# A change to a kernel

A Trainium2 kernel in Tile. Each change is traced through the code before it is run; then its result is given, and at the end why.

## The inputs

From the reference program:

~~~python
D_MODEL = 1024
BATCH = 1
SEQ = 512
DEPTH = 2
GRID_W = 64
CTX_LEN = 256
N_MIXERS = 3
N_A_LAYERS = (DEPTH + 2) // N_MIXERS
N_B_LAYERS = (DEPTH + 1) // N_MIXERS
N_C_LAYERS = DEPTH // N_MIXERS
BLOCK = 128
WINDOW = 128
BAND = BLOCK + 2 * WINDOW
A_HEAD_DIM = 64
A_HEADS = D_MODEL // A_HEAD_DIM
A_KV_HEADS = A_HEADS // 4
A_GROUP = A_HEADS // A_KV_HEADS
A_Q_DIM = A_HEADS * A_HEAD_DIM
A_KV_DIM = A_KV_HEADS * A_HEAD_DIM
A_QKV_DIM = A_Q_DIM + 2 * A_KV_DIM
CHUNK = 128
B_WIDTH = D_MODEL
B_GROUPS = 8
B_GROUP_W = B_WIDTH // B_GROUPS
C_HEAD_DIM = 128
C_HEADS = D_MODEL // C_HEAD_DIM
C_KV_HEADS = C_HEADS // 2
C_GROUP = C_HEADS // C_KV_HEADS
C_Q_DIM = C_HEADS * C_HEAD_DIM
C_KV_DIM = C_KV_HEADS * C_HEAD_DIM
C_QKV_DIM = C_Q_DIM + 2 * C_KV_DIM
FFN_HIDDEN = int(math.ceil(8 * D_MODEL / 3 / 256)) * 256
ROPE_THETA = 10000.0
RMS_EPS = 1e-6
LN_EPS = 1e-5
NEG_INF = -1e30
kernel_name = 'hybrid_interleaved_dit_prefix_ctx'
_drawn_inputs = setup_inputs
def setup_inputs(seed: int = 0) -> dict:
    key = jax.random.key(seed)
    ks = jax.random.split(key, 24)
    def nrm(k, shape, scale):
        return jax.random.normal(k, shape, jnp.float32) * scale
    d = D_MODEL
    return {
        'x': nrm(ks[0], (BATCH, SEQ, d), 1.0),
        'c': nrm(ks[1], (BATCH, d), 1.0),
        'ctx': nrm(ks[2], (BATCH, CTX_LEN, d), 1.0),
        'c_ctx': nrm(ks[3], (d,), 1.0),
        'ada_w': nrm(ks[4], (DEPTH, d, 6 * d), 0.5 * d ** -0.5),
        'ada_b': nrm(ks[5], (DEPTH, 6 * d), 0.01),
        'norm_g': 1.0 + nrm(ks[6], (DEPTH, 4, d), 0.01),
        'ffn_w_in': nrm(ks[7], (DEPTH, d, 2 * FFN_HIDDEN), d ** -0.5),
        'ffn_w_out': nrm(ks[8], (DEPTH, FFN_HIDDEN, d), FFN_HIDDEN ** -0.5),
        'a_w_qkv': nrm(ks[9], (N_A_LAYERS, d, A_QKV_DIM), d ** -0.5),
        'a_w_o': nrm(ks[10], (N_A_LAYERS, A_Q_DIM, d), A_Q_DIM ** -0.5),
        'a_sink': nrm(ks[11], (N_A_LAYERS, A_HEADS), 0.5),
        'b_w_in': nrm(ks[12], (N_B_LAYERS, d, 2 * B_WIDTH), d ** -0.5),
        'b_b_in': nrm(ks[13], (N_B_LAYERS, 2 * B_WIDTH), 0.01),
        'b_ln_g': 1.0 + nrm(ks[14], (N_B_LAYERS, B_WIDTH), 0.01),
        'b_ln_b': nrm(ks[15], (N_B_LAYERS, B_WIDTH), 0.01),
        'b_w_s': nrm(ks[16], (N_B_LAYERS, B_GROUPS, CHUNK, CHUNK), CHUNK ** -0.5),
        'b_b_s': 1.0 + nrm(ks[17], (N_B_LAYERS, B_GROUPS, CHUNK), 0.02),
        'b_w_o': nrm(ks[18], (N_B_LAYERS, B_WIDTH, d), B_WIDTH ** -0.5),
        'c_w_qkv': nrm(ks[19], (N_C_LAYERS, d, C_QKV_DIM), d ** -0.5),
        'c_w_o': nrm(ks[20], (N_C_LAYERS, C_Q_DIM, d), C_Q_DIM ** -0.5),
        'c_q_g': 1.0 + nrm(ks[21], (N_C_LAYERS, C_HEAD_DIM), 0.01),
        'c_k_g': 1.0 + nrm(ks[22], (N_C_LAYERS, C_HEAD_DIM), 0.01),
    }
def setup_inputs(seed=0):
    import zlib
    import numpy as np
    out = dict(_drawn_inputs(seed))
    spreads = {}
    factors = {'norm_g': 6.111,
     'a_sink': 8.0,
     'b_b_in': 44.381,
     'b_ln_g': 64.0,
     'b_ln_b': 64.0,
     'b_b_s': 55.801}
    for name, (base, spread) in spreads.items():
        noise = np.random.default_rng([zlib.crc32(name.encode()), seed]).standard_normal(out[name].shape)
        drawn = base * np.exp(spread * noise) if base else spread * noise
        out[name] = jnp.asarray(drawn.astype(out[name].dtype))
    for name, factor in factors.items():
        out[name] = (out[name] * factor).astype(out[name].dtype)
    return out
~~~

## The kernel

This version passes the check below. Parts that the changes do not touch are left out, as marked.

~~~python
from contextlib import ExitStack
import concourse.bass as bass
import concourse.tile as tile
from concourse import mybir
from concourse._compat import with_exitstack
F32 = mybir.dt.float32
F32R = mybir.dt.float32r
BF16 = mybir.dt.bfloat16
AF = mybir.ActivationFunctionType
ALU = mybir.AluOpType
AX = mybir.AxisListType
P = 128
D = 1024
KC = D // P
SEQ = 512
NT = SEQ // P
CTX = 256
NCT = CTX // P
HEADS = 16
KVH = 4
GRP = HEADS // KVH
HD = 64
FF = 2816
NFF = FF // P
G8 = 8
RMS_EPS = 1e-6
LN_EPS = 1e-5
NEG = -1e30
NKEY = SEQ + CTX
@with_exitstack
def backbone_kernel(ctx: ExitStack, tc: tile.TileContext, a, out):
    nc = tc.nc
    PSUM = bass.MemoryType.PSUM
    def pool(name, bufs=1, **kw):
        return tc.tile_pool(name=name, bufs=bufs, reuse_waits="tile", **kw)
    base = ctx.enter_context(pool("base"))
    def dma(dst, src):
        nc.sync.dma_start(out=dst, in_=src)
    def split(hi, lo, src):
        nc.scalar.copy(out=hi, in_=src)
        nc.vector.tensor_tensor(out=lo, in0=src, in1=hi.bitcast(F32), op=ALU.subtract)
    def small(k, name):
        return base.tile([P, k], F32, name=name, tag="small", bufs=12)
    mhalf = base.tile([P, 1], F32, name="mhalf")
    nc.vector.memset(mhalf, -0.5)
    def rstd_of(ms, eps, name):
        r = small(1, name)
        nc.vector.tensor_scalar(out=r, in0=ms, scalar1=eps, scalar2=None, op0=ALU.add)
        nc.gpsimd.tensor_tensor(out=r, in0=r, in1=mhalf, op=ALU.pow)
        return r
    def mean_square(src, name, bias=None):
        ms = small(1, name)
        junk = base.tile([P, D], BF16, name="junk", tag="junk", bufs=1)
        nc.scalar.activation(out=junk, in_=src, func=AF.Square, scale=1.0 / 32.0, accum_out=ms,
                             **({} if bias is None else {"bias": bias}))
        return ms
    def vec(name, cols=D):
        return base.tile([P, cols], F32, name=name, tag="vec", bufs=6)
# ... lines 59 to 65 stand in the diff
        def __init__(self, srcs):
            self.srcs, self.raws, self.parts = srcs, {}, {}
            self.n_raw = self.n_split = 0
        def _fetch(self, upto):
            while self.n_raw < min(upto, len(self.srcs)):
                t = raw("w_raw")
                dma(t, self.srcs[self.n_raw])
                self.raws[self.n_raw] = t
                self.n_raw += 1
        def ahead(self, i, n=2):
            while self.n_split < min(i + n, len(self.srcs)):
                u = self.n_split
                self._fetch(u + 1)
                t, got = self.raws.pop(u), []
                for h in range(2):
                    hi = base.tile([P, D], F32R, name="w_hi", tag="w_hi", bufs=4)
                    lo = base.tile([P, D], F32R, name="w_lo", tag="w_lo", bufs=4)
                    split(hi, lo, t[:, h * D:(h + 1) * D])
                    got.append((hi, lo))
                self.parts[u] = got
                self.n_split += 1
            if n == 2:
                self._fetch(i + 3)
        def get(self, i, n=2):
# ... lines 90 to 101 stand in the diff
    dma(ident, a["ident"])
    cols = base.tile([P, 3 * KC], F32, name="cols")
# ... lines 104 to 110 stand in the diff
    ones32 = small(1, "ones32")
    nc.vector.memset(ones32, 1.0)
    nc.scalar.copy(out=ones, in_=ones32.to_broadcast([P, P]))
    nsink = base.tile([P, HEADS], F32, name="nsink")
# ... lines 115 to 176 stand in the diff
                return
    attn = pool("attn")
    attn_p = attn.__enter__()
# ... lines 180 to 189 stand in the diff
    psA_p = psA.__enter__()
    def slotA(name):
# ... lines 192 to 392 stand in the diff
            nc.vector.tensor_tensor_reduce(out=s, in0=s, in1=msk, scale=1.0, scalar=-3.0e38,
# ... lines 394 to 400 stand in the diff
        nc.vector.tensor_tensor(out=st[:, 0:4], in0=st[:, 4:8], in1=sinks[:, g * GRP:(g + 1) * GRP], op=ALU.add)
        nc.scalar.activation(out=st[:, 12:16], in_=st[:, 0:4], func=AF.Exp)
        nc.vector.tensor_tensor(out=st[:, 8:12], in0=st[:, 8:12], in1=st[:, 12:16], op=ALU.add)
        nc.vector.reciprocal(out=st[:, 12:16], in_=st[:, 8:12])
        for j in range(GRP):
            nc.gpsimd.tensor_scalar(out=probs[j][:, 0:n], in0=probs[j][:, 0:n], scalar1=st[:, 12 + j:13 + j],
                                    scalar2=1.0, op0=ALU.mult, op1=ALU.mult)
        return kt, probs
    def values(t, g, kt, probs):
# ... lines 410 to 416 stand in the diff
            hi, lo = pt[:, 0:512], pt[:, 512:1024]
            split(hi, lo, ps)
# ... lines 419 to 447 stand in the diff
    def chain(t, ps, G, nxt):
        r = rstd_of(mean_square(ps, "msy"), RMS_EPS, "ry")
        tmp = big("tmp")
        nc.vector.scalar_tensor_tensor(out=tmp[:, 0:D], in0=ps, scalar=r, in1=G, op0=ALU.mult, op1=ALU.mult)
        nc.vector.tensor_tensor(out=x[:, t, :], in0=x[:, t, :], in1=tmp[:, 0:D], op=ALU.add)
        if nxt is None:
            dma(out[t], x[:, t, :])
            return
        S, B, H = nxt
# ... lines 457 to 491 stand in the diff
        return st
    def new_h():
        return hb.tile([P, 2 * KC, SEQ], F32R, name="H", tag="H", bufs=1)
    def ffn(layer, H, nxt_of, bg=None):
        with pool(f"ffn{layer}") as fp:
            act = fp.tile([P, NFF, SEQ], F32, name="act")
            def unit(ps, parts, c0, c1):
                for z in range(2):
                    dst = ps[:, z * 512 + c0:z * 512 + c1]
                    for k in range(KC):
                        hi, lo = (p[:, (k % 4) * 256 + z * P:(k % 4) * 256 + (z + 1) * P] for p in parts[k // 4])
# ... lines 503 to 511 left out
            for c in range(0, SEQ, 256):
                for n in range(2):
                    unit(p0[n], w0[n], c, c + 256)
            for n in range(2):
                gated(n, p0[n])
            for n in range(2, NFF):
                ps = slot("f")
# ... lines 519 to 543 stand in the diff
    rows = [vec("brow0")] + [gp.tile([P, D], F32, name=f"row{i}", tag="rows", bufs=2) for i in range(2)]
    for i in range(3):
        dma(rows[i], a["brow"][i].partition_broadcast(P))
    bs = vec("bs")
    dma(bs, a["bs"].partition_broadcast(P))
    bu = base.tile([P, KC], F32, name="bu")
    dma(bu, a["bu"])
    wraw = raw("ws_raw")
    dma(wraw[:, 0:D], a["ws"])
    whi = gp.tile([P, D], F32R, name="ws_hi")
    wlo = gp.tile([P, D], F32R, name="ws_lo")
# ... lines 555 to 558 left out
    parts = [ws.get(GM0), ws.get(GM0 + 1)]
# ... lines 560 to 564 left out
    parts = [ws.get(GM0 + 2), ws.get(GM0 + 3)]
    for t in range(NT):
# ... lines 567 to 570 left out
        tmp = big("vtmp")
        v, w = tmp[:, 0:D], tmp[:, D:]
        nc.vector.tensor_tensor(out=v, in0=v_ps[t], in1=rows[0], op=ALU.add)
        s = small(1, "vsum")
        nc.scalar.activation(out=w, in_=v, func=AF.Gelu, accum_out=s)
        mu = small(2, "mu")
        nc.vector.tensor_scalar(out=mu[:, 0:1], in0=s, scalar1=1.0 / D, scalar2=None, op0=ALU.mult)
        nc.vector.tensor_scalar(out=mu[:, 1:2], in0=s, scalar1=-1.0 / D / 32.0, scalar2=None, op0=ALU.mult)
        r = rstd_of(mean_square(w, "var", bias=mu[:, 1:2]), LN_EPS, "rv")
        nc.vector.tensor_scalar(out=v, in0=w, scalar1=mu[:, 0:1], scalar2=r, op0=ALU.subtract, op1=ALU.mult)
# ... lines 581 to 587 stand in the diff
        for n in range(NT):
            dst = ps[:, n * P:(n + 1) * P]
            c = slice(g * P, (g + 1) * P)
# ... lines 591 to 597 stand in the diff
        nc.vector.tensor_tensor(out=uT, in0=uT, in1=m, op=ALU.mult)
    uTs = {}
    for u in range(4):
        parts = ws.get(GM0 + 4 + u)
        ps = slot("u")
        for z in range(2):
            g = 2 * u + z
            dst = ps[:, z * 512:(z + 1) * 512]
            for k in range(KC):
                hi, lo = (p[:, (k % 4) * 256 + z * P:(k % 4) * 256 + (z + 1) * P] for p in parts[k // 4])
                nc.tensor.matmul(dst, hi, H[:, k, :], start=k == 0, stop=False)
                nc.tensor.matmul(dst, hi, H[:, KC + k, :], start=False, stop=False)
                nc.tensor.matmul(dst, lo, H[:, k, :], start=False, stop=k == KC - 1)
            uT = gp.tile([P, SEQ], F32, name="uT", tag="uT", bufs=8)
            nc.scalar.activation(out=uT, in_=dst, func=AF.Gelu, bias=bu[:, g:g + 1])
            uTs[g] = uT
# ... lines 614 to 628 stand in the diff
    cont = np.ascontiguousarray
    def rows(w):
        return w.reshape(-1, 2, P, D).transpose(0, 2, 1, 3).reshape(-1, P, 2 * D)
    def pair_cols(wa, wb):
        n = wa.shape[1] // P
        s = np.stack([wa.reshape(KC, P, n, P), wb.reshape(KC, P, n, P)], axis=3)
        return s.transpose(2, 1, 0, 3, 4).reshape(n, P, 2 * D)
# ... lines 636 to 652 stand in the diff
    o["cols"] = cont(np.concatenate([col(g["ada_b"][0, :D]), col(g["ada_b"][0, D:2 * D]), col(g["norm_g"][0, 0])], axis=1))
    o["cc"] = cont(np.concatenate([col(g["c"][0]), col(g["c_ctx"])], axis=1))
    o["x"] = cont(g["x"].reshape(NT, P, D))
    o["ctx"] = cont(g["ctx"].reshape(NCT, P, D))
    o["norm_g"] = cont(g["norm_g"])
    o["sink"] = cont(g["a_sink"][0])
    o["brow"] = cont(np.stack([g["b_b_in"][0, D:], g["b_ln_g"][0], g["b_ln_b"][0]]))
# ... lines 660 to 664 left out
    prev = np.where(i[None, :] >= i[:, None], 0.0, NEG).astype(np.float32)
    nxt = np.where(i[None, :] <= i[:, None], 0.0, NEG).astype(np.float32)
# ... lines 667 to 672 left out
    cos = np.cos(ang.astype(np.float64)).astype(np.float32)
    sin = np.sin(ang.astype(np.float64)).astype(np.float32)
# ... lines 675 to 688 left out
~~~

## The check

Each version is built for the chip and then run in the instruction-level simulator with its race detector on. The run must end, and the outputs must be finite and agree with the reference within bounds. A version can fail by a data race, a semaphore race, a deadlock, NaN or inf, wrong values, a read of memory that it has not written, or a refusal by the build. The simulator fills memory that was never written with NaN and refuses most reads of bytes that still belong to an earlier tile. Tile gives a tile its slot at its first write; tiles of one tag take their slots in the order in which the code first writes them, while other ready work may be reordered; a deadlock over slots is found when the kernel is built. The race detector takes semaphore waits and drains, with what follows from them, as order. Queue order serves between TensorE's matmuls and transposes, except in the row-tile case below; on another engine it does not order a compute instruction's write after an earlier compute instruction's read, whatever the distance. It also counts as data races, when nothing orders them, two engines on one PSUM bank and 32-partition quadrant, reads included; two matmuls from different row tiles of one tiling mode into one bank and quadrant; and two Pool instructions in which different Q7 cores both read or both write the same 16 partitions, the cores being counted from each operand's start partition. A wait on an engine's compute instruction covers its earlier compute instructions. Most reads of SBUF or PSUM bytes last written under another tensor's name are refused, padding included.

## Change 1, to the kernel above

~~~diff
--- before.py
+++ after.py
@@ -59,7 +59,7 @@
     def big(name):
         return base.tile([P, 2 * D], F32, name=name, tag="big", bufs=2)
     def stage(name):
-        return base.tile([P, D], F32R, name=name, tag="stg", bufs=3)
+        return base.tile([P, D], F32R, name=name, tag="stg", bufs=4)
     def raw(name):
         return base.tile([P, 2 * D], F32, name=name, tag="raw", bufs=2)
     class Stream:
@@ -90,12 +90,28 @@
             self.ahead(i, n)
             return self.parts[i]
     W = a["w"]
+    W = a["w"]
+    QKV0, NQ = 0, 6
     QKV0, NQ = 0, 6
     WO0 = NQ
+    WO0 = NQ
+    F1 = [WO0 + 4, WO0 + 4 + 33 + 12]
     F1 = [WO0 + 4, WO0 + 4 + 33 + 12]
     F2 = [F1[0] + 22, F1[1] + 22]
+    F2 = [F1[0] + 22, F1[1] + 22]
+    GM0 = F2[0] + 11
     GM0 = F2[0] + 11
     ws = Stream([W[u] for u in range(F2[1] + 11)])
+    ws = Stream([W[u] for u in range(F2[1] + 11)])
+    def mm3(dst, lh, ll, rh, rl, first, last):
+        nc.tensor.matmul(dst, lh, rh, start=first, stop=False)
+        nc.tensor.matmul(dst, lh, rl, start=False, stop=False)
+        nc.tensor.matmul(dst, ll, rh, start=False, stop=last)
+    def mm_a(ps, lh, ll, whi, wlo, first, last):
+        for i, (l, w) in enumerate(((lh, whi), (lh, wlo), (ll, whi))):
+            for n in range(2):
+                nc.tensor.matmul(ps[:, n * 512:(n + 1) * 512], l, w[:, n * 512:(n + 1) * 512],
+                                 start=first and i == 0, stop=last and i == 2)
     cc = base.tile([P, 2 * KC], F32, name="cc")
     dma(cc, a["cc"])
     ident = base.tile([P, P], F32, name="ident")
@@ -104,7 +120,6 @@
     dma(cols, a["cols"])
     sinks = base.tile([P, HEADS], F32, name="sinks")
     dma(sinks, a["sink"].partition_broadcast(P))
-    x = base.tile([P, NT, D], F32, name="x")
     sc = base.tile([P, 2 * KC], F32, name="sc")
     nc.scalar.activation(out=sc, in_=cc, func=AF.Silu)
     ones = base.tile([P, P], F32R, name="ones")
@@ -115,62 +130,51 @@
     nc.vector.tensor_scalar(out=nsink, in0=sinks, scalar1=-1.0, scalar2=None, op0=ALU.mult)
     sc1 = base.tile([P, KC], F32, name="sc1")
     nc.vector.tensor_scalar(out=sc1, in0=cols[:, KC:2 * KC], scalar1=1.0, scalar2=None, op0=ALU.add)
-    def ada_pair(layer, pair, psp, tag, finish):
-        acc = [vec("acc0"), vec("acc1")]
-        for h in range(2):
-            nc.gpsimd.memset(acc[h], 0.0)
-            dma(acc[h][0:1, :], a["ada_b"][layer, pair][:, h * D:(h + 1) * D])
-        yield
-        for k in range(KC):
-            t = raw("ada_raw")
-            dma(t, a["ada"][layer, pair, k])
-            for h in range(2):
-                nc.vector.scalar_tensor_tensor(out=acc[h], in0=t[:, h * D:(h + 1) * D], scalar=sc[:, k:k + 1],
-                                               in1=acc[h], op0=ALU.mult, op1=ALU.add)
-            yield
-        for h in range(2):
-            hi, lo = stage("acc_hi"), stage("acc_lo")
-            split(hi, lo, acc[h])
-            ps = psp.tile([P, D], F32, name="ada_ps", tag=tag)
-            for part in (hi, lo):
-                for n in range(2):
-                    nc.tensor.matmul(ps[:, n * 512:(n + 1) * 512], ones, part[:, n * 512:(n + 1) * 512],
-                                     start=part is hi, stop=part is lo)
-            finish(h, ps)
-            yield
-    def norm_row(layer, j):
-        t = vec("norm_row")
+    V = {}
+    def norm_row(layer, j, name):
+        t = vec(name)
         dma(t, a["norm_g"][layer, j].partition_broadcast(P))
         return t
-    def shift_vec(ps, name):
-        t = vec(name)
-        nc.scalar.copy(out=t, in_=ps)
-        return t
-    def scale_vec(ps, layer, j, name):
-        g = norm_row(layer, j)
-        nc.vector.scalar_tensor_tensor(out=g, in0=ps, scalar=1.0, in1=g, op0=ALU.add, op1=ALU.mult)
-        return g
-    def gate_vec(ps, layer, j, name):
-        g = norm_row(layer, j)
-        nc.vector.tensor_tensor(out=g, in0=ps, in1=g, op=ALU.mult)
-        return g
-    V = {}
-    def ada_finish(layer, pair):
-        def f(h, ps):
-            s = 2 * pair + h
-            if s == 0:
-                V[layer, "Bm"] = shift_vec(ps, "Bm")
-            elif s == 1:
-                V[layer, "Sm"] = scale_vec(ps, layer, 0, "Sm")
-            elif s == 2:
-                V[layer, "Gm"] = gate_vec(ps, layer, 1, "Gm")
-            elif s == 3:
-                V[layer, "Bf"] = shift_vec(ps, "Bf")
-            elif s == 4:
-                V[layer, "Sf"] = scale_vec(ps, layer, 2, "Sf")
+    def ada_section(layer, s, bank, on_pool=False):
+        acc = vec("acc")
+        nc.gpsimd.memset(acc, 0.0)
+        dma(acc[0:1, :], a["ada_b"][layer, s])
+        yield
+        for u in range(KC // 2):
+            t = raw("ada_raw")
+            dma(t, a["ada"][layer, s, u])
+            for h in range(2):
+                w, f = t[:, h * D:(h + 1) * D], sc[:, 2 * u + h:2 * u + h + 1]
+                if on_pool:
+                    for c in range(0, D, 512):
+                        wc, ac = w[:, c:c + 512], acc[:, c:c + 512]
+                        nc.gpsimd.tensor_scalar(out=wc, in0=wc, scalar1=f, scalar2=1.0, op0=ALU.mult, op1=ALU.mult)
+                        nc.gpsimd.tensor_tensor(out=ac, in0=ac, in1=wc, op=ALU.add)
+                else:
+                    nc.vector.scalar_tensor_tensor(out=acc, in0=w, scalar=f, in1=acc, op0=ALU.mult, op1=ALU.add)
+                yield
+        hi, lo = stage("acc_hi"), stage("acc_lo")
+        split(hi, lo, acc)
+        if s in (0, 3):
+            row = vec("shift")
+        else:
+            row = norm_row(layer, {1: 0, 2: 1, 4: 2, 5: 3}[s], "gain")
+        for c in range(0, D, 512):
+            ps = bank("ada_ps")[:, 0:512]
+            nc.tensor.matmul(ps, ones, hi[:, c:c + 512], start=True, stop=False)
+            nc.tensor.matmul(ps, ones, lo[:, c:c + 512], start=False, stop=True)
+            r = row[:, c:c + 512]
+            if s in (0, 3):
+                nc.scalar.copy(out=r, in_=ps)
+            elif s in (1, 4):
+                nc.vector.scalar_tensor_tensor(out=r, in0=ps, scalar=1.0, in1=r, op0=ALU.add, op1=ALU.mult)
             else:
-                V[layer, "Gf"] = gate_vec(ps, layer, 3, "Gf")
-        return f
+                nc.vector.tensor_tensor(out=r, in0=ps, in1=r, op=ALU.mult)
+            yield
+        V[layer, s] = row
+    def ada(layer, sections, bank, on_pool=()):
+        for s in sections:
+            yield from ada_section(layer, s, bank, s in on_pool)
     def run(bg, n=1):
         for _ in range(n):
             if next(bg, "end") == "end":
@@ -180,10 +184,8 @@
     khi = attn_p.tile([P, KVH, NKEY], F32R, name="khi")
     klo = attn_p.tile([P, KVH, NKEY], F32R, name="klo")
     vhl = attn_p.tile([P, NT + NCT, KVH, 2 * HD], F32R, name="vhl")
-    hbA = pool("hbA")
-    hbA_p = hbA.__enter__()
-    HA = hbA_p.tile([P, 2 * KC, SEQ], F32R, name="HA")
-    rope = hbA_p.tile([P, NT, 96], F32, name="rope")
+    HA = attn_p.tile([P, 2 * KC, SEQ], F32R, name="HA")
+    rope = attn_p.tile([P, NT, 96], F32, name="rope")
     first = pool("first")
     first_p = first.__enter__()
     psA = pool("psA", bufs=4, space=PSUM)
@@ -192,201 +194,176 @@
         return psA_p.tile([P, D], F32, name=name, tag="b2")
     xnT = [vec(f"xnT{i}") for i in range(4)]
     cnT = [vec(f"cnT{i}") for i in range(2)]
-    for t in range(NT):
-        dma(x[:, t, :], a["x"][t])
+    def ada0_fetch(k):
+        t = (raw if k % 2 else big)("ada0")
+        dma(t, a["ada0"][k])
+        return t
+    ada0 = {0: ada0_fetch(0)}
+    xin = []
+    for t in range(NT + NCT):
+        xn = base.tile([P, D], F32, name="xn", tag="stg", bufs=4)
+        dma(xn, a["x"][t] if t < NT else a["ctx"][t - NT])
+        xin.append(xn)
+        if t == 1:
+            ada0[1] = ada0_fetch(1)
     dma(rope, a["rope"])
-    craw = big("ctx_raw")
-    for t in range(NCT):
-        dma(craw[:, t * D:(t + 1) * D], a["ctx"][t])
     for t in range(NT + NCT):
-        src = x[:, t, :] if t < NT else craw[:, (t - NT) * D:(t - NT + 1) * D]
-        r = rstd_of(mean_square(src, "ms0"), RMS_EPS, "r0")
-        xn = base.tile([P, D], F32, name="xn", tag="stg", bufs=3)
-        nc.vector.tensor_scalar(out=xn, in0=src, scalar1=r, scalar2=None, op0=ALU.mult)
+        xn = xin[t]
+        r = rstd_of(mean_square(xn, "ms0"), RMS_EPS, "r0")
+        nc.vector.tensor_scalar(out=xn, in0=xn, scalar1=r, scalar2=None, op0=ALU.mult)
         ps = slotA("xT")
         for k in range(KC):
             nc.tensor.transpose(ps[:, k * P:(k + 1) * P], xn[:, k * P:(k + 1) * P], ident)
-        if t < NT:
-            for q in range(4):
-                d = xnT[q].rearrange("p (k s) -> p k s", k=2)[:, :, t * P:(t + 1) * P]
-                s = ps[:, q * 256:(q + 1) * 256].rearrange("p (k s) -> p k s", k=2)
-                if q % 2:
-                    nc.vector.tensor_copy(out=d, in_=s)
+        kk = 2 if t < NT else 4
+        c0 = (t if t < NT else t - NT) * P
+        for q, dst in enumerate(xnT if t < NT else cnT):
+            nc.scalar.copy(out=dst.rearrange("p (k s) -> p k s", k=kk)[:, :, c0:c0 + P],
+                           in_=ps[:, q * kk * P:(q + 1) * kk * P].rearrange("p (k s) -> p k s", k=kk))
+    def columns(acc, k, name):
+        ps = slotA(name)
+        for j in range(2):
+            nc.tensor.transpose(ps[:, j * P:(j + 1) * P], acc[:, j * P:(j + 1) * P], ident)
+        red, sb = small(2, "red"), small(2, "sb")
+        nc.vector.tensor_reduce(out=red, in_=ps[:, 0:2 * P].rearrange("p (j s) -> p j s", j=2), axis=AX.X, op=ALU.add)
+        nc.vector.tensor_tensor(out=sb[:, 0:1], in0=red[:, 0:1], in1=cols[:, k:k + 1], op=ALU.add)
+        nc.vector.tensor_scalar(out=sb[:, 1:2], in0=red[:, 1:2], scalar1=sc1[:, k:k + 1],
+                                scalar2=cols[:, 2 * KC + k:2 * KC + k + 1], op0=ALU.add, op1=ALU.mult)
+        return sb
+    def modulated(hi, lo, src, sb, n):
+        hf = first_p.tile([P, n], F32, name="hf", tag=f"hf{n}", bufs=2 if n == SEQ else 1)
+        nc.scalar.activation(out=hf, in_=src, func=AF.Identity, scale=sb[:, 1:2], bias=sb[:, 0:1])
+        split(hi, lo, hf)
+    kv_ps = [slotA("kv_lat0"), slotA("kv_lat1"), slotA("kv_ctx")]
+    for k in range(KC):
+        src = ada0.pop(k) if k in ada0 else ada0_fetch(k)
+        acc = first_p.tile([P, 256], F32, name="acc0", tag="acc0", bufs=2)
+        nc.vector.tensor_scalar(out=acc, in0=src[:, 0:256], scalar1=sc[:, 0:1], scalar2=None, op0=ALU.mult)
+        for r in range(1, KC):
+            nc.vector.scalar_tensor_tensor(out=acc, in0=src[:, r * 256:(r + 1) * 256],
+                                           scalar=sc[:, r:r + 1], in1=acc, op0=ALU.mult, op1=ALU.add)
+        accc = first_p.tile([P, 256], F32, name="accc", tag="accc", bufs=2)
+        for hh in range(2):
+            prod = first_p.tile([P, D], F32, name="prod", tag="prod", bufs=1)
+            for r in range(4):
+                i = hh * 4 + r
+                s, d, f = src[:, i * 256:(i + 1) * 256], prod[:, r * 256:(r + 1) * 256], sc[:, KC + i:KC + i + 1]
+                if r:
+                    nc.scalar.activation(out=d, in_=s, func=AF.Copy, scale=f)
                 else:
-                    nc.scalar.copy(out=d, in_=s)
-        else:
-            c0 = (t - NT) * P
-            for q in range(2):
-                d = cnT[q].rearrange("p (k s) -> p k s", k=4)[:, :, c0:c0 + P]
-                s = ps[:, q * 512:(q + 1) * 512].rearrange("p (k s) -> p k s", k=4)
-                if q % 2:
-                    nc.vector.tensor_copy(out=d, in_=s)
-                else:
-                    nc.scalar.copy(out=d, in_=s)
-    kv_ps = [slotA("kv_lat0"), slotA("kv_lat1")]
-    kvc_ps = slotA("kv_ctx")
-    for k in range(KC):
-        src = (raw if k % 2 else big)("ada0")
-        dma(src, a["ada0"][k])
-        acc = first_p.tile([P, 512], F32, name="acc0", tag="acc0", bufs=2)
-        nc.vector.tensor_scalar(out=acc[:, 0:256], in0=src[:, 0:256], scalar1=sc[:, 0:1], scalar2=None, op0=ALU.mult)
-        for r in range(1, KC):
-            nc.vector.scalar_tensor_tensor(out=acc[:, 0:256], in0=src[:, r * 256:(r + 1) * 256],
-                                           scalar=sc[:, r:r + 1], in1=acc[:, 0:256], op0=ALU.mult, op1=ALU.add)
-        nc.vector.tensor_scalar(out=acc[:, 256:512], in0=src[:, 0:256], scalar1=sc[:, KC:KC + 1], scalar2=None, op0=ALU.mult)
-        for r in range(1, KC):
-            nc.vector.scalar_tensor_tensor(out=acc[:, 256:512], in0=src[:, r * 256:(r + 1) * 256],
-                                           scalar=sc[:, KC + r:KC + r + 1], in1=acc[:, 256:512],
-                                           op0=ALU.mult, op1=ALU.add)
-        ps = slotA("accT")
-        for j in range(4):
-            nc.tensor.transpose(ps[:, j * P:(j + 1) * P], acc[:, j * P:(j + 1) * P], ident)
-        red = small(4, "red")
-        nc.vector.tensor_reduce(out=red, in_=ps[:, 0:512].rearrange("p (j s) -> p j s", j=4),
-                                axis=AX.X, op=ALU.add)
-        sb = small(4, "sb")
-        rv = red.rearrange("p (l s) -> p l s", s=2)
-        nc.vector.tensor_scalar(out=sb[:, 0:2], in0=rv[:, :, 0], scalar1=cols[:, k:k + 1], scalar2=None, op0=ALU.add)
-        nc.vector.tensor_scalar(out=sb[:, 2:4], in0=rv[:, :, 1], scalar1=sc1[:, k:k + 1],
-                                scalar2=cols[:, 2 * KC + k:2 * KC + k + 1], op0=ALU.add, op1=ALU.mult)
-        hf = first_p.tile([P, 768], F32, name="hf", tag="hf", bufs=1)
-        hc = first_p.tile([P, 512], F32R, name="hc", tag="hc", bufs=2)
-        xk = xnT[k // 2][:, (k % 2) * 512:(k % 2 + 1) * 512]
-        ck = cnT[k // 4][:, (k % 4) * 256:(k % 4 + 1) * 256]
-        nc.scalar.activation(out=hf[:, 0:512], in_=xk, func=AF.Identity, scale=sb[:, 2:3], bias=sb[:, 0:1])
-        nc.scalar.activation(out=hf[:, 512:768], in_=ck, func=AF.Identity, scale=sb[:, 3:4], bias=sb[:, 1:2])
-        split(HA[:, k, :], HA[:, KC + k, :], hf[:, 0:512])
-        split(hc[:, 0:256], hc[:, 256:512], hf[:, 512:768])
+                    nc.gpsimd.tensor_scalar(out=d, in0=s, scalar1=f, scalar2=1.0, op0=ALU.mult, op1=ALU.mult)
+            nc.gpsimd.tensor_tensor(out=prod[:, 0:512], in0=prod[:, 0:512], in1=prod[:, 512:1024], op=ALU.add)
+            if hh == 0:
+                nc.gpsimd.tensor_tensor(out=accc, in0=prod[:, 0:256], in1=prod[:, 256:512], op=ALU.add)
+            else:
+                nc.gpsimd.tensor_tensor(out=accc, in0=accc, in1=prod[:, 0:256], op=ALU.add)
+                nc.gpsimd.tensor_tensor(out=accc, in0=accc, in1=prod[:, 256:512], op=ALU.add)
+        sb = columns(acc, k, "accT")
+        modulated(HA[:, k, :], HA[:, KC + k, :], xnT[k // 2][:, (k % 2) * 512:(k % 2 + 1) * 512], sb, SEQ)
         if k % 4 == 0:
             parts = ws.get(k // 4, 1)
         whi, wlo = (p[:, (k % 2) * 512:(k % 2 + 1) * 512] for p in parts[(k % 4) // 2])
-        for t in range(NT + NCT):
-            if t < NT:
-                dst = kv_ps[t // 2][:, (t % 2) * 512:(t % 2 + 1) * 512]
-                lh, ll = HA[:, k, t * P:(t + 1) * P], HA[:, KC + k, t * P:(t + 1) * P]
-            else:
-                j = t - NT
-                dst = kvc_ps[:, j * 512:(j + 1) * 512]
-                lh, ll = hc[:, j * P:(j + 1) * P], hc[:, 256 + j * P:256 + (j + 1) * P]
-            nc.tensor.matmul(dst, lh, whi, start=k == 0, stop=False)
-            nc.tensor.matmul(dst, lh, wlo, start=False, stop=False)
-            nc.tensor.matmul(dst, ll, whi, start=False, stop=k == KC - 1)
+        for t in range(NT):
+            mm3(kv_ps[t // 2][:, (t % 2) * 512:(t % 2 + 1) * 512], HA[:, k, t * P:(t + 1) * P],
+                HA[:, KC + k, t * P:(t + 1) * P], whi, wlo, k == 0, k == KC - 1)
+        sbc = columns(accc, k, "acccT")
+        hc = first_p.tile([P, 512], F32R, name="hc", tag="hc", bufs=2)
+        modulated(hc[:, 0:256], hc[:, 256:512], cnT[k // 4][:, (k % 4) * 256:(k % 4 + 1) * 256], sbc, CTX)
+        for t in range(NCT):
+            mm3(kv_ps[2][:, t * 512:(t + 1) * 512], hc[:, t * P:(t + 1) * P], hc[:, 256 + t * P:256 + (t + 1) * P],
+                whi, wlo, k == 0, k == KC - 1)
     first.__exit__(None, None, None)
-    qpool = pool("qpool", side="right")
-    qT = qpool.__enter__().tile([P, HEADS, SEQ], F32R, name="qT")
-    def rotate(dst, src, src_sb, t, heads, tmp):
-        s4 = src.rearrange("p (h z d) -> p h z d", h=heads, z=2)
-        b4 = src_sb.rearrange("p (h z d) -> p h z d", h=heads, z=2)
-        m4 = tmp.rearrange("p (h z d) -> p h z d", h=heads, z=2)
-        d4 = dst.rearrange("p (h z d) -> p h z d", h=heads, z=2)
-        cos = rope[:, t, 0:32].unsqueeze(1).to_broadcast([P, heads, 32])
+    att = pool("att")
+    att_p = att.__enter__()
+    def rotate(dst, src, tmp, t, nt, heads):
+        s4, d4, m4 = (v.rearrange("p (t h z d) -> p t h z d", t=nt, h=heads, z=2) for v in (src, dst, tmp))
+        def table(c):
+            return rope[:, t:t + nt, c:c + 32].unsqueeze(2).to_broadcast([P, nt, heads, 32])
         for z in range(2):
-            sin = rope[:, t, 32 + 32 * z:64 + 32 * z].unsqueeze(1).to_broadcast([P, heads, 32])
-            nc.gpsimd.tensor_tensor(out=m4[:, :, z, :], in0=b4[:, :, 1 - z, :], in1=sin, op=ALU.mult)
-            nc.vector.tensor_tensor(out=d4[:, :, z, :], in0=s4[:, :, z, :], in1=cos, op=ALU.mult)
+            nc.gpsimd.tensor_tensor(out=m4[:, :, :, z, :], in0=s4[:, :, :, 1 - z, :], in1=table(32 + 32 * z), op=ALU.mult)
+            nc.vector.tensor_tensor(out=d4[:, :, :, z, :], in0=s4[:, :, :, z, :], in1=table(0), op=ALU.mult)
         nc.vector.tensor_tensor(out=dst, in0=dst, in1=tmp, op=ALU.add)
+    def q_project(dst, parts, t, ks):
+        for k in ks:
+            hi, lo = (p[:, (k % 4) * 256:(k % 4 + 1) * 256] for p in parts[k // 4])
+            mm3(dst, HA[:, k, t * P:(t + 1) * P], HA[:, KC + k, t * P:(t + 1) * P], hi, lo, k == 0, k == KC - 1)
+    def q_rotate(qsb, t):
+        tmp = vec("qr")
+        qr, qm = tmp[:, 0:512], tmp[:, 512:1024]
+        rotate(qr, qsb, qm, t, 2, GRP)
+        qs = stage("qs").rearrange("p (h d) -> p h d", h=8)
+        q3 = qr.rearrange("p (h d) -> p h d", h=8)
+        nc.scalar.activation(out=qs[:, :, 0:HD], in_=q3, func=AF.Copy, scale=HD ** -0.5)
+        nc.vector.scalar_tensor_tensor(out=qs[:, :, HD:], in0=q3, scalar=HD ** -0.5,
+                                       in1=qs[:, :, 0:HD].bitcast(F32), op0=ALU.mult, op1=ALU.subtract)
+        return qs
+    def q_turn(qT, qs, t, bank):
+        for i in range(2):
+            ps = bank("qT_ps")[:, 0:512]
+            for h in range(GRP):
+                nc.tensor.transpose(ps[:, h * P:(h + 1) * P], qs[:, i * GRP + h, :].bitcast(F32), ident)
+            nc.scalar.copy(out=qT[:, :, (t + i) * P:(t + i + 1) * P], in_=ps.rearrange("p (h s) -> p h s", h=GRP))
+    def new_qT():
+        return att_p.tile([P, GRP, SEQ], F32R, name="qT", tag="qT", bufs=2)
+    q_sb = []
+    parts = ws.get(2)
+    q_ps = slotA("q0")
+    for t in range(NT):
+        q_project(q_ps[:, t * 256:(t + 1) * 256], parts, t, range(KC))
+        if t % 2:
+            qsb = vec("qsb")[:, 0:512]
+            nc.scalar.copy(out=qsb, in_=q_ps[:, (t // 2) * 512:(t // 2 + 1) * 512])
+            q_sb.append(qsb)
     for t in range(NT + NCT):
-        src = (kv_ps[t // 2] if t < NT else kvc_ps)[:, (t % 2) * 512:(t % 2 + 1) * 512]
+        src = kv_ps[t // 2][:, (t % 2) * 512:(t % 2 + 1) * 512]
         kr = vec("kr")
         k2 = kr[:, 0:512].rearrange("p (h w d) -> p h w d", h=KVH, w=2)
+        kt = vec("kt")
+        nc.scalar.copy(out=kr[:, 512:768], in_=src[:, 0:256])
+        vs = src[:, 256:512].rearrange("p (h d) -> p h d", h=KVH)
+        split(vhl[:, t, :, 0:HD], vhl[:, t, :, HD:], vs)
+        ksrc = kr[:, 512:768]
         if t < NT:
-            nc.scalar.copy(out=kr[:, 512:768], in_=src[:, 0:256])
-            kt = vec("kt")
-            rotate(kt[:, 0:256], src[:, 0:256], kr[:, 512:768], t, KVH, kt[:, 256:512])
+            rotate(kt[:, 0:256], ksrc, kt[:, 256:512], t, 1, KVH)
             ksrc = kt[:, 0:256]
-        else:
-            ksrc = src[:, 0:256]
         for w in range(2):
             nc.scalar.copy(out=k2[:, :, w, :], in_=ksrc.rearrange("p (h d) -> p h d", h=KVH))
-        vs = src[:, 256:512].rearrange("p (h d) -> p h d", h=KVH)
-        split(vhl[:, t, :, 0:HD], vhl[:, t, :, HD:], vs)
         ps = slotA("kT")
         for h in range(KVH):
             nc.tensor.transpose(ps[:, h * P:(h + 1) * P], kr[:, h * P:(h + 1) * P], ident)
         split(khi[:, :, t * P:(t + 1) * P], klo[:, :, t * P:(t + 1) * P],
               ps[:, 0:512].rearrange("p (h s) -> p h s", h=KVH))
-    def mm_a(ps, lh, ll, whi, wlo, first, last):
-        seq = ((lh, whi), (lh, wlo), (ll, whi))
-        for i, (l, w) in enumerate(seq):
-            for n in range(2):
-                nc.tensor.matmul(ps[:, n * 512:(n + 1) * 512], l, w[:, n * 512:(n + 1) * 512],
-                                 start=first and i == 0, stop=last and i == 2)
-    bg = ada_pair(0, 1, psA_p, "b2", ada_finish(0, 1))
-    q_ps = [slotA(f"q{t}") for t in range(NT)]
-    for u in range(4):
-        parts = ws.get(2 + u)
-        for h in range(2):
-            k = 2 * u + h
-            for t in range(NT):
-                mm_a(q_ps[t], HA[:, k, t * P:(t + 1) * P], HA[:, KC + k, t * P:(t + 1) * P],
-                     *parts[h], k == 0, k == KC - 1)
-            run(bg)
-    run(bg)
-    for t in range(NT):
-        qsb = vec("qsb")
-        nc.scalar.copy(out=qsb, in_=q_ps[t])
-        qr, qm = vec("qr"), vec("qm")
-        rotate(qr, q_ps[t], qsb, t, HEADS, qm)
-        for hh in range(2):
-            qs = stage("qs").rearrange("p (h d) -> p h d", h=8)
-            q3 = qr[:, hh * 512:(hh + 1) * 512].rearrange("p (h d) -> p h d", h=8)
-            nc.scalar.activation(out=qs[:, :, 0:HD], in_=q3, func=AF.Copy, scale=HD ** -0.5)
-            nc.vector.scalar_tensor_tensor(out=qs[:, :, HD:], in0=q3, scalar=HD ** -0.5,
-                                           in1=qs[:, :, 0:HD].bitcast(F32), op0=ALU.mult, op1=ALU.subtract)
-            ps = slotA("qT_ps")
-            for h in range(8):
-                nc.tensor.transpose(ps[:, h * P:(h + 1) * P], qs[:, h, :].bitcast(F32), ident)
-            s = ps.rearrange("p (h s) -> p h s", h=8)
-            d = qT[:, hh * 8:hh * 8 + 8, t * P:(t + 1) * P]
-            if hh:
-                nc.vector.tensor_copy(out=d, in_=s)
-            else:
-                nc.scalar.copy(out=d, in_=s)
-    for _ in bg:
-        pass
+    qT = new_qT()
+    for i in range(2):
+        q_turn(qT, q_rotate(q_sb[i], 2 * i), 2 * i, slotA)
     psA.__exit__(None, None, None)
-    hbA.__exit__(None, None, None)
-    att = pool("att")
-    att_p = att.__enter__()
     psS = pool("psS", space=PSUM)
     psS_p = psS.__enter__()
     mask = att_p.tile([P, 7 * P], F32, name="mask")
     dma(mask, a["mask"])
     oT = [big("oT0"), big("oT1")]
+    def bank_q(name):
+        return psS_p.tile([P, 512], F32, name=name, tag="q", bufs=1)
+    def bank_t(name):
+        return psS_p.tile([P, 512], F32, name=name, tag="pT", bufs=2)
     def blocks(t):
         if t == 0:
-            return [0, 1, 4, 5], 1
+            return [0, 1, 4, 5], 0, 1, [(0, 2), (2, 4)]
         if t == NT - 1:
-            return [4, 5, t - 1, t], 3
-        return [t - 1, t, t + 1, 4, 5], 0
-    def runs(kt):
-        got, i = [], 0
-        while i < len(kt):
-            j = i + 1
-            while j < len(kt) and kt[j] == kt[j - 1] + 1 and j != 4:
-                j += 1
-            got.append((i, j))
-            i = j
-        return got
-    def scores(t, g):
-        kt, m0 = blocks(t)
-        if len(kt) == 5:
-            off = P
-            rs = [(0, 3), (3, 5)]
-        else:
-            off = 0
-            rs = [(0, 2), (2, 4)]
+            return [4, 5, t - 1, t], 0, 3, [(0, 2), (2, 4)]
+        return [t - 1, t, t + 1, 4, 5], P, 0, [(0, 3), (3, 5)]
+    def scores(t, g, qT):
+        kt, off, m0, runs = blocks(t)
         n = len(kt) * P
         msk = mask[:, m0 * P:m0 * P + n]
-        st = att_p.tile([P, 16], F32, name="st", tag="st", bufs=4)
+        st = att_p.tile([P, 16], F32, name="st", tag="st", bufs=3)
         probs = []
         for j in range(GRP):
             h = g * GRP + j
             ps = psS_p.tile([P, D], F32, name="s_ps", tag="s", bufs=2)
-            for i, (c0, c1) in enumerate(rs):
+            q = qT[:, j, t * P:(t + 1) * P]
+            for c0, c1 in runs:
                 dst = ps[:, off + c0 * P:off + c1 * P]
                 k0 = kt[c0] * P
-                q = qT[:, h, t * P:(t + 1) * P]
                 nc.tensor.matmul(dst, q, khi[:, g, k0:k0 + (c1 - c0) * P], start=True, stop=False)
                 nc.tensor.matmul(dst, q, klo[:, g, k0:k0 + (c1 - c0) * P], start=False, stop=True)
             s = ps[:, off:off + n]
@@ -394,7 +371,7 @@
                                            op0=ALU.add, op1=ALU.max, accum_out=st[:, j:j + 1])
             nc.vector.tensor_scalar(out=st[:, 4 + j:5 + j], in0=st[:, j:j + 1], scalar1=-1.0,
                                     scalar2=nsink[:, h:h + 1], op0=ALU.mult, op1=ALU.min)
-            p = att_p.tile([P, 5 * P], F32, name="p", tag="p", bufs=6)
+            p = att_p.tile([P, 5 * P], F32, name="p", tag="p", bufs=8)
             nc.scalar.activation(out=p[:, 0:n], in_=s, func=AF.Exp, bias=st[:, 4 + j:5 + j],
                                  accum_out=st[:, 8 + j:9 + j])
             probs.append(p)
@@ -410,7 +387,7 @@
         o = psS_p.tile([P, 512], F32, name="o_ps", tag="o", bufs=1)
         nb = len(kt)
         for i in range(nb):
-            ps = psS_p.tile([P, 512], F32, name="pT_ps", tag="pT", bufs=3)
+            ps = bank_t("pT_ps")
             for j in range(GRP):
                 nc.tensor.transpose(ps[:, j * P:(j + 1) * P], probs[j][:, i * P:(i + 1) * P], ident)
             pt = stage("pt")
@@ -419,29 +396,52 @@
             v = vhl[:, kt[i], g, :]
             nc.tensor.matmul(o, v, hi, start=i == 0, stop=False)
             nc.tensor.matmul(o, v, lo, start=False, stop=i == nb - 1)
-        tmp = att_p.tile([HD, 512], F32, name="o_lo", tag="o_lo", bufs=2)
-        nc.scalar.copy(out=tmp, in_=o[HD:P, :])
-        ov = o[0:HD, :].rearrange("p (c z s) -> p c z s", c=2, z=2)
-        tv = tmp.rearrange("p (c z s) -> p c z s", c=2, z=2)
         dst = oT[g // 2].rearrange("p (c s) -> p c s", c=4)
+        parts = []
         for z in range(2):
-            nc.vector.tensor_tensor(out=dst[z * HD:(z + 1) * HD, (g % 2) * 2:(g % 2) * 2 + 2, t * P:(t + 1) * P],
-                                    in0=ov[:, :, z, :], in1=tv[:, :, z, :], op=ALU.add)
-    todo = [(t, g) for g in range(KVH) for t in range(NT)]
+            tmp = att_p.tile([HD, 512], F32, name="o_sb", tag=f"o_sb{z}", bufs=1)
+            nc.scalar.copy(out=tmp, in_=o[z * HD:(z + 1) * HD, :])
+            parts.append(tmp.rearrange("p (c z s) -> p c z s", c=2, z=2))
+        for z in range(2):
+            nc.gpsimd.tensor_tensor(out=dst[z * HD:(z + 1) * HD, (g % 2) * 2:(g % 2) * 2 + 2, t * P:(t + 1) * P],
+                                    in0=parts[0][:, :, z, :], in1=parts[1][:, :, z, :], op=ALU.add)
+    def filler(g):
+        if g == KVH:
+            while True:
+                yield None
+        parts = ws.get(2 + g)
+        nq = new_qT()
+        for i in range(2):
+            ps = bank_q("q_ps")
+            q_project(ps[:, 0:256], parts, 2 * i, range(KC))
+            yield nq
+            q_project(ps[:, 256:512], parts, 2 * i + 1, range(KC))
+            qsb = vec("qsb")[:, 0:512]
+            nc.scalar.copy(out=qsb, in_=ps)
+            q_turn(nq, q_rotate(qsb, 2 * i), 2 * i, bank_t)
+            yield nq
+    bg = ada(0, (2, 3, 4), bank_t, on_pool=(2, 3))
     prev = None
-    for n, (t, g) in enumerate(todo):
-        cur = (t, g, *scores(t, g))
-        if prev is not None:
-            values(*prev)
-        prev = cur
-        if n == len(todo) - 3:
-            ws.ahead(WO0 - 1)
+    for g in range(KVH):
+        fill = filler(g + 1)
+        for t in range(NT):
+            cur = (t, g, *scores(t, g, qT))
+            if prev is not None:
+                values(*prev)
+            nq = next(fill)
+            run(bg, 2)
+            prev = cur
+        qT = nq
     values(*prev)
+    for _ in bg:
+        pass
     psS.__exit__(None, None, None)
     att.__exit__(None, None, None)
-    qpool.__exit__(None, None, None)
     attn.__exit__(None, None, None)
     hb = ctx.enter_context(pool("hb"))
+    x = hb.tile([P, NT, D], F32, name="x")
+    for t in range(NT):
+        dma(x[:, t, :], a["x"][t])
     psM = ctx.enter_context(pool("psM", bufs=4, space=PSUM))
     def slot(name):
         return psM.tile([P, D], F32, name=name, tag="b2")
@@ -457,35 +457,30 @@
         r = rstd_of(mean_square(x[:, t, :], "msx"), RMS_EPS, "rx")
         h = tmp[:, D:2 * D]
         nc.vector.scalar_tensor_tensor(out=h, in0=x[:, t, :], scalar=r, in1=S, op0=ALU.mult, op1=ALU.mult)
-        nc.vector.tensor_tensor(out=h, in0=h, in1=B, op=ALU.add)
+        nc.gpsimd.tensor_tensor(out=h, in0=h, in1=B, op=ALU.add)
         pt = slot("hT")
         for k in range(KC):
             nc.tensor.transpose(pt[:, k * P:(k + 1) * P], h[:, k * P:(k + 1) * P], ident)
         split(H[:, 0:KC, t * P:(t + 1) * P], H[:, KC:, t * P:(t + 1) * P],
               pt.rearrange("p (k s) -> p k s", k=KC))
-    def down(u0, nu, lhs, G, nxt_of, tail=1, bg=None):
+    def down(u0, nu, lhs, G, nxt_of, bg=None):
         ps = [slot(f"y{t}") for t in range(NT)]
         nk = 2 * nu
-        def chunk(k, st, t, parts):
-            mm_a(ps[t], st[:, t * P:(t + 1) * P], st[:, 512 + t * P:512 + (t + 1) * P], *parts, k == 0, k == nk - 1)
-        for u in range(nu - tail):
-            parts = ws.get(u0 + u)
-            for h in range(2):
-                st = lhs(2 * u + h)
-                for t in range(NT):
-                    chunk(2 * u + h, st, t, parts[h])
+        for u in [*range(nu - 2), None]:
+            todo = []
+            for v in ([u] if u is not None else [nu - 2, nu - 1]):
+                parts = ws.get(u0 + v)
+                todo += [(2 * v + h, lhs(2 * v + h), parts[h]) for h in range(2)]
+            if u is None:
+                nxt = nxt_of()
+            for t in range(NT):
+                for k, st, parts in todo:
+                    mm_a(ps[t], st[:, t * P:(t + 1) * P], st[:, 512 + t * P:512 + (t + 1) * P], *parts,
+                         k == 0, k == nk - 1)
+                if u is None:
+                    chain(t, ps[t], G, nxt)
             if bg is not None:
                 run(bg)
-        last = []
-        for u in range(nu - tail, nu):
-            parts = ws.get(u0 + u)
-            for h in range(2):
-                last.append((2 * u + h, lhs(2 * u + h), parts[h]))
-        nxt = nxt_of()
-        for t in range(NT):
-            for k, st, parts in last:
-                chunk(k, st, t, parts)
-            chain(t, ps[t], G, nxt)
     def staged(src):
         st = stage("st")
         split(st[:, 0:512], st[:, 512:1024], src)
@@ -519,25 +514,22 @@
                 unit(ps, ws.get(F1[layer] + n), 0, SEQ)
                 gated(n, ps)
                 if bg is not None:
-                    run(bg)
+                    run(bg, 2)
             if bg is not None:
                 for _ in bg:
                     pass
-            down(F2[layer], NFF // 2, lambda k: staged(act[:, k, :]), V[layer, "Gf"], nxt_of)
-    bg = ada_pair(0, 2, psM, "b2", ada_finish(0, 2))
-    for _ in bg:
-        pass
+            down(F2[layer], NFF // 2, lambda k: staged(act[:, k, :]), V[layer, 5], nxt_of)
     H = new_h()
-    down(WO0, 4, lambda k: staged(oT[k // 4][:, (k % 4) * 512:(k % 4 + 1) * 512]), V[0, "Gm"],
-         lambda: (V[0, "Sf"], V[0, "Bf"], H))
-    def pairs(layer, which):
-        for p in which:
-            yield from ada_pair(layer, p, psM, "b2", ada_finish(layer, p))
+    down(WO0, 4, lambda k: staged(oT[k // 4][:, (k % 4) * 512:(k % 4 + 1) * 512]), V[0, 2],
+         lambda: (V[0, 4], V[0, 3], H))
     Hn = []
     def to_gmlp():
         Hn.append(new_h())
-        return V[1, "Sm"], V[1, "Bm"], Hn[0]
-    ffn(0, H, to_gmlp, pairs(1, (0, 1)))
+        return V[1, 1], V[1, 0], Hn[0]
+    def later():
+        yield from ada(0, (5,), slot)
+        yield from ada(1, (0, 1, 2), slot)
+    ffn(0, H, to_gmlp, later())
     H = Hn.pop()
     gm = pool("gmlp")
     gp = gm.__enter__()
@@ -581,7 +573,7 @@
         nc.vector.tensor_tensor(out=v, in0=v, in1=rows[1], op=ALU.mult)
         nc.vector.tensor_tensor(out=v, in0=v, in1=rows[2], op=ALU.add)
         split(vhi[:, t, :], vlo[:, t, :], v)
-    bg = pairs(1, (2,))
+    bg = ada(1, (3, 4), slot)
     tt = {}
     def mixed(g, uT):
         ps = slot("mix")
@@ -591,7 +583,7 @@
             nc.tensor.matmul(dst, vhi[:, n, c], whi[:, c], start=True, stop=False)
             nc.tensor.matmul(dst, vhi[:, n, c], wlo[:, c], start=False, stop=False)
             nc.tensor.matmul(dst, vlo[:, n, c], whi[:, c], start=False, stop=True)
-        m = gp.tile([P, SEQ], F32, name="m", tag="m", bufs=2)
+        m = gp.tile([P, SEQ], F32, name="m", tag="m", bufs=1)
         nc.vector.tensor_tensor(out=m.rearrange("p (n s) -> p n s", n=NT),
                                 in0=ps[:, 0:512].rearrange("p (n s) -> p n s", n=NT),
                                 in1=bs[:, g * P:(g + 1) * P].unsqueeze(1).to_broadcast([P, NT, P]), op=ALU.add)
@@ -614,15 +606,15 @@
         if u >= 1:
             for g in (2 * u - 2, 2 * u - 1):
                 mixed(g, uTs[g])
-        run(bg, 2)
+        run(bg, 6)
     for g in (6, 7):
         mixed(g, uTs[g])
     for _ in bg:
         pass
     H = new_h()
-    down(GM0 + 8, 4, lambda k: staged(uTs[k]), V[1, "Gm"], lambda: (V[1, "Sf"], V[1, "Bf"], H))
+    down(GM0 + 8, 4, lambda k: staged(uTs[k]), V[1, 2], lambda: (V[1, 4], V[1, 3], H))
     gm.__exit__(None, None, None)
-    ffn(1, H, lambda: None)
+    ffn(1, H, lambda: None, ada(1, (5,), slot))
 def _layout(inputs):
     import numpy as np
     g = {k: np.asarray(v) for k, v in inputs.items()}
@@ -636,17 +628,18 @@
     qkv = g["a_w_qkv"][0]
     bw = g["b_w_in"][0]
     kv = qkv[:, D:].reshape(2, 4, P, 512).transpose(0, 2, 1, 3).reshape(2, P, 2 * D)
+    qcols = qkv[:, :D].reshape(KC, P, 4, 256).transpose(2, 1, 0, 3).reshape(4, P, 2 * D)
     def ffn(i):
         w = g["ffn_w_in"][i]
         return [pair_cols(w[:, :FF], w[:, FF:]), rows(g["ffn_w_out"][i])]
     ub = bw[:, :D].reshape(D, 4, 2, P)
-    units = [kv, rows(qkv[:, :D]), rows(g["a_w_o"][0]), *ffn(0), rows(bw[:, D:]),
+    units = [kv, qcols, rows(g["a_w_o"][0]), *ffn(0), rows(bw[:, D:]),
              pair_cols(ub[:, :, 0].reshape(D, 512), ub[:, :, 1].reshape(D, 512)),
              rows(g["b_w_o"][0]), *ffn(1)]
     o = {"w": np.concatenate(units, axis=0)}
     ada = g["ada_w"]
-    o["ada"] = cont(ada.reshape(2, KC, P, 3, 2 * D).transpose(0, 3, 1, 2, 4))
-    o["ada_b"] = cont(g["ada_b"].reshape(2, 3, 1, 2 * D))
+    o["ada"] = cont(ada.reshape(2, 4, 2, P, 6, D).transpose(0, 4, 1, 3, 2, 5).reshape(2, 6, 4, P, 2 * D))
+    o["ada_b"] = cont(g["ada_b"].reshape(2, 6, 1, D))
     a0 = ada[0][:, :2 * D].reshape(KC, P, 2, KC, P)
     o["ada0"] = cont(a0.transpose(3, 1, 0, 2, 4).reshape(KC, P, 2 * D))
     col = lambda v: v.reshape(KC, P).T
~~~

### Trace

1. Hunks in order.
- `stage`: tag `stg` goes from 3 to 4 slots.
- Constants are duplicated, a second `ws` replaces the first before any fetch, and `mm3` and `mm_a` move up.
- `x` leaves `base`.
- `ada_pair` becomes `ada_section`, which touches tags `vec` (6 slots), `raw`, `stg` and a caller's PSUM tag.
- `HA` and `rope` move to `attn_p`.
- The prologue loads six `xn` tiles into `stg`, prefetches `ada0`, adds `columns`, `modulated` and Pool work for `accc`, then come a new q projection, a changed K rotation, pool `att` opened earlier, the new PSUM tag `q`, and `pT` with 2 slots instead of 3.
- `p` goes to 8 slots, `st` to 3.
- `values`: new `o_sb` copies and a Pool add.
- The attention loop gains `filler` and `bg`; `x` is loaded into `hb`.
- `chain`: the `B` add moves to Pool; `down` gets a tail of two units.
- `ffn` and gMLP: new `bg` schedules; `m` goes to 1 slot.
- Layout: `qcols`, `ada`, `ada_b` reshaped.

2. Six `xn` tiles, four `stg` slots. Does the fifth load block for ever? `xin[4]` needs the slot of `xin[0]`, released after `mean_square`, `rstd_of`, the in-place scale and eight transposes. None needs a later DMA: `ident` is loaded earlier and `slotA("xT")` has four free slots. `ada0[0]` sits in `big`, `ada0[1]` in `raw`. No cycle forms here.

3. PSUM in the prologue. `b2` has 4 slots of 2 banks. `kv_ps` holds 3 through the k loop; `accT` and `acccT` alternate in the fourth, each released by its `tensor_reduce`. `q0` then takes the fourth, and its two `qsb` copies release it before the first `kT`. In `psS`: `s` 2×2, `o` 1, `pT` 2, `q` 1 = 8 banks, exactly full. In `q_ps`, t=0 and t=1 share bank 0: the group for t=1 starts after t=0's last matmul, and the Trainium skill, "PSUM — Partial Sum Buffer", states that a first matmul clears the bits, not the data, so t=0's result stays.

4. `vec` slots before attention. `xnT` and `cnT` fill all 6 and are released by `modulated` at k=7 at the latest. Then `q_sb` holds 2, and each K trip writes `kr` and `kt`: 4. For t=4 and 5, `kt` is never written and so gets no slot. `q_rotate` adds one `qr`. The count stays within 6.

5. `vec` slots during attention. A section has 1+8+2 = 11 yields; three sections give 33. The loop runs 16 trips × `run(bg, 2)` = 32; the drain loop finishes the rest. Section 2 ends at trip 6, section 3 at trip 11. Live in trips 7 to 12: row 2, `acc`, row 3, plus `qsb` and `qr` = 5. At the end: rows 2, 3, `acc`, row 4 = 4, with `filler(4)` idle. `raw`: `ws.get(3)` fetches up to unit 5 only after units 3 and 4 are split, leaving one raw tile live; `ada_raw` cycles in the other slot, and in `ws.get(4)` unit 5 is split before unit 6 is fetched. Closed by count.

6. `w_hi` slots in the new tail of `down`. The tag has `bufs=4`, two tiles per unit, so two units are live at most. `get(self, i, n=2)` calls `self.ahead(i, n)`, which splits while `n_split < min(i + n, len(self.srcs))`. First call, `down(WO0, 4, ...)`, u0=6, nu=4:
- u=0: `get(6)` splits through unit 7; matmuls consume unit 6.
- u=1: `get(7)` splits unit 8 into unit 6's slots; matmuls consume unit 7.
- u=None, v=2: `get(8)` splits unit 9 into unit 7's slots. `lhs(4)`, `lhs(5)` follow.
- v=3: `ws.get(u0 + v)` = `get(9)` splits unit 10, since 11 < 88 sources (F2[1] = 55+22 = 77, plus 11). Units 8 and 9 hold all four slots.
- `lhs(6)` and `lhs(7)` are written next, and the matmuls after them.

7. Who releases slots for unit 10? Unit 8's tiles are last read by `mm_a` at t=3, k=4 and 5. In program order the matmuls run t=0: k=4,5,6,7, then t=1, and so on. If `lhs(6)` stood behind the split of unit 10 on ScalarE, and t=0's k=6 matmul ahead of t=3's k=4 on TensorE, a cycle would close. But `st` is tag `stg` and `hi` is tag `w_hi`: first-write order does not bind these two tags to each other here, and other ready work may be reordered. `lhs(6)` needs only `oT` and a `stg` slot. The four `st` tiles for k=4..7 fill the 4 slots, those for k=2,3 having been released at u=1. So the split of unit 10 waits for t=3, k=4, and nothing those matmuls need depends on unit 10. `chain` uses `junk`, `small`, `big`, `b2`, not `stg` or `w_hi`. This question closes.

8. `big` slots in that first `down`. The tag has `bufs=2`, and `oT = [big("oT0"), big("oT1")]` hold both. `chain(0, ...)` writes `tmp = big("tmp")`. oT0 is last read by `lhs(3)`, so its slot is free. The slot question closes.

9. PSUM in the tail. `ps` y0..y3 hold all four `b2` slots; `chain(0)` reads y0 last at the `tmp[:, 0:D]` write, which frees the slot for `hT`. Closed. `new_h()` in `nxt_of` waits for the old `H`, last read by `unit` before `down`.

10. `vec` in the FFN and gMLP. After the first `down`, rows (0,2..4) are released. `later()` has 44 yields against 20×2 = 40 runs plus the drain; live at most 4 rows and one `acc` = 5. In gMLP: row (1,2), `brow0`, `bs` = 3; `brow0` is released after the v loop; `acc`, rows 3 and 4 give 5. `ffn(1)` evaluates `V[1, 5]` after the drain. `V[0, 5]` likewise.

11. Pool operands in `values`. The new add is `nc.gpsimd.tensor_tensor(out=dst[z * HD:(z + 1) * HD, ...], in0=parts[0]..., in1=parts[1]...)`. Inputs are SBUF tiles on partitions 0–63, both starting at 0. z=0 writes partitions 0–63; z=1 writes partitions 64–127. Counted from each operand's start, both instructions read partitions 0–63 with cores 0–3: same cores. The writes are disjoint. Other Pool writes to `dst[64:128]` also start at 64. Do reads by different cores meet elsewhere? `sc`, `rope`, `mhalf`, `st` always start at partition 0. `oT` is read only by ScalarE and VectorE. Between the two adds, and among these reads, the race rule is not met. The Trainium skill, "GPSIMD Engine Reference", gives core k partitions 16k to 16k+15; whether a Pool output may start 64 partitions from its inputs, it does not say. No verdict rests on that.

12. PSUM with two engines. `xT` copies are now ScalarE only. In the K loop ScalarE reads `src` for `kr` and the hi half, VectorE reads it for the lo half after `hi.bitcast(F32)` is written, which orders it behind both ScalarE reads. For the next t in the neighbouring bank nothing is shared. Pool in `rotate` reads `kr[:, 512:768]`, `qsb` and `rope`, all SBUF.

13. Values and layout. `qcols[g][p, k*256+c]` is row k*128+p of group g; half k//4, offset (k%4)*256 matches `q_project`. `ada[l,s,u][p, h*D+d]` is row (2u+h)*128+p, matching `sc[:, 2u+h]`. `filler` yields four times for four trips. `columns` uses shift from `red[:,0]`, scale from `red[:,1]`, as before. `mask` offsets equal the old ones. `x` is reloaded before `chain`.

14. SBUF per partition, attention phase, KiB. `base`: vec 24, big 16, raw 16, stg 16, w_hi 16, w_lo 16, junk 2, small items about 2 = 108. `attn`: 12+12+12+32+1.5 = 69.5. `att`: qT 16, mask 3.5, p 20, o_sb 4, st 0.2 = 43.7. Total 221.2 KiB = 226,500 bytes. The Trainium skill, "SBUF — State Buffer", gives 224 KiB active and about 208 usable after descriptor scratch. Passing code as a check: q phase had base 108−4+16 = 120, attn 36, hbA 33.5, qT 32 = 221.5 KiB, and it built. In bytes, new large items: 108,544 + 71,168 + 44,544 = 224,256; old: 120,832 + 36,864 + 34,304 + 32,768 = 224,768. The new peak lies about 300 bytes below the old one after `st`. So the limit in force is above 208, and this phase fits. Later phases: base −12, `x` +16 in `hb`, gMLP `m` −2: FFN 108+48+48 = 204; gMLP 108+48+ rows 8, ws 8, vhi/vlo 32, uT 16, m 2 = 222 = about 2 KiB over the old 220, some 0.5 KiB over the old peak; its tile lines 555–564 are left out.

15. Weighing. No slot cycle, race or wrong index follows from the printed lines. The riskiest new access is the split of unit 10 in the tail of `down`, closed in step 7 because nothing that the matmuls freeing its slots need depends on unit 10. Next come the gMLP space total, under 224 KiB by the printed sizes, and the shifted Pool output. The forecast is a pass.

Verdict before the run: it passes the check (chance of passing: 57 in 100).

### Result

The version passed the check.

## Why change 1 passed

A near version deadlocked:

~~~text
DeadlockException: Deadlock detected!
Tile ada_ps_2630 (needed by I-2631, InstMatmult from kernel.py::164) is waiting for a slot of tag 'q' of pool 'psS' (bufs=1); all of that tag's slots are held by q_ps_2600.
Tile ada_raw_2982 (needed by I-2983, InstDMACopy from kernel.py::38) is waiting for a slot of tag 'raw' of pool 'base' (bufs=2); all of that tag's slots are held by ada_raw_2790, ada_raw_2886.
Tile s_ps_2908 (needed by I-2909, InstMatmult from kernel.py::367) is waiting for a slot of tag 's' of pool 'psS' (bufs=2); all of that tag's slots are held by s_ps_2890, s_ps_2899.
[cut]
~~~

From that version to this one:

~~~diff
--- before.py
+++ after.py
@@ -421,5 +421,5 @@
             q_turn(nq, q_rotate(qsb, 2 * i), 2 * i, bank_t)
             yield nq
-    bg = ada(0, (2, 3, 4), bank_q, on_pool=(2, 3))
+    bg = ada(0, (2, 3, 4), bank_t, on_pool=(2, 3))
     prev = None
     for g in range(KVH):
~~~

The deciding line is `bg = ada(0, (2, 3, 4), bank_t, on_pool=(2, 3))`. `filler` writes half of `q_ps` (tag `q`, `bufs=1`), yields, and frees it only at `nc.scalar.copy(out=qsb, in_=ps)` one trip later. `run(bg, 2)` stands in between.

With `bank_q`, `ada_ps` needs that one slot, as the message states: `ada_ps_2630` waits on `q_ps_2600`. The message is cut, so the rest of the cycle is likely, not shown. A section has 11 yields, so section 3 reaches its matmuls at calls 21 and 22, in trip 11, with `q_ps` half written. Its `row = vec("shift")` is first written by `nc.scalar.copy(out=r, in_=ps)`, after `ada_ps`. The check's rule is that tiles of one tag are first written in code order. So `qsb`, also tag `vec`, waits for `shift`; `shift` waits for `ada_ps`; `ada_ps` waits for `q_ps`; `q_ps` waits for `qsb`. Section 2 meets the same overlap in trip 5, but a DMA writes its row first, so no cycle closes there. The `raw` and `s` lines are likely followers.

With `bank_t`, `ada_ps` takes tag `pT`. Each `pT` tile is written and read with no yield in between, so `ada_ps` never waits on `q_ps`.

The trace in hindsight. One slip is in step 1: only `mm_a` moves up, while `mm3` is new in the diff; no verdict rests on it. Steps 5 to 9 closed real slot risks by count, and step 7 applied the first-write rule correctly. The deciding place was missed: step 3 only summed the `psS` banks, and no step asked which tag `ada_ps` takes while `q_ps` is held across `yield nq`. Step 5 counted `vec` slots but not their first-write order.

Step 14 took the 32 KiB for `vhi`/`vlo` from use, the allocation being left out, and inferred the space limit from the passing build. Step 11 stayed open on the shifted Pool output. The result settles space and shows that build and simulator accept that output; on the chip it is not run.

To carry over. When generators are interleaved, list each tile held across a `yield` and check that the work placed in between needs no slot of that tag. If it does, check whether the instruction that frees the tile first-writes into a tag where that waiting work comes earlier in code order.
